# A change to a kernel

A Trainium2 kernel in Tile. Each change is traced through the code before it is run; then its result is given, and at the end why.

## The inputs

From the reference program:

~~~python
D_MODEL = 1024
BATCH = 1
SEQ = 1024
DEPTH = 2
DEC_BATCH = 1
DEC_SEQ = 64
PAST_LEN = 256
CHUNK = 64
N_MIXERS = 2
N_ATTN = (DEPTH + 1) // 2
N_HGRN = DEPTH // 2
N_HEADS = 16
N_KV = 4
HEAD_DIM = 64
GROUP = N_HEADS // N_KV
ROT_DIM = HEAD_DIM // 4
ROPE_THETA = 500000.0
WINDOW = 128
WIN_CHUNKS = WINDOW // CHUNK
Q_DIM = N_HEADS * HEAD_DIM
KV_DIM = N_KV * HEAD_DIM
HG_EXPAND = 128
HG_HEADS = D_MODEL // HG_EXPAND
HG_DK = HG_EXPAND
HG_DV = D_MODEL // HG_HEADS
HG_F = HG_HEADS * HG_DK
D_FF = 4 * D_MODEL
EPS = 1e-5
kernel_name = "hybrid_swa_sink_hgrn2_stream_step"
_drawn_inputs = setup_inputs
def setup_inputs(seed: int = 0) -> dict:
    key = jax.random.key(seed)
    ks = jax.random.split(key, 20)
    f32 = jnp.float32
    def nrm(k, shape, scale):
        return jax.random.normal(k, shape, f32) * scale
    cache_rows = min(WINDOW, PAST_LEN)
    return {
        "x_prompt": nrm(ks[0], (BATCH, SEQ, D_MODEL), 1.0),
        "x_sample": nrm(ks[1], (DEC_BATCH, DEC_SEQ, D_MODEL), 1.0),
        "cache_k": nrm(ks[2], (N_ATTN, DEC_BATCH, cache_rows, N_KV, HEAD_DIM), 1.0),
        "cache_v": nrm(ks[3], (N_ATTN, DEC_BATCH, cache_rows, N_KV, HEAD_DIM), 1.0),
        "state_s": nrm(ks[4], (N_HGRN, DEC_BATCH, HG_HEADS, HG_DK, HG_DV), 0.5),
        "mixer_norm": 1.0 + nrm(ks[5], (DEPTH, D_MODEL), 0.01),
        "mlp_norm": 1.0 + nrm(ks[6], (DEPTH, D_MODEL), 0.01),
        "attn_w_qkv": nrm(ks[7], (N_ATTN, D_MODEL, Q_DIM + 2 * KV_DIM), D_MODEL ** -0.5),
        "attn_w_o": nrm(ks[8], (N_ATTN, Q_DIM, D_MODEL), Q_DIM ** -0.5),
        "attn_sinks": nrm(ks[9], (N_ATTN, N_HEADS), 0.5),
        "hgrn_w_in": nrm(ks[10], (N_HGRN, D_MODEL, 2 * HG_F + 2 * D_MODEL), D_MODEL ** -0.5),
        "hgrn_lb": nrm(ks[11], (N_HGRN, HG_F), 1.0),
        "hgrn_out_norm": 1.0 + nrm(ks[12], (N_HGRN, HG_DV), 0.01),
        "hgrn_w_o": nrm(ks[13], (N_HGRN, D_MODEL, D_MODEL), D_MODEL ** -0.5),
        "mlp_w_up": nrm(ks[14], (DEPTH, D_MODEL, D_FF), D_MODEL ** -0.5),
        "mlp_w_down": nrm(ks[15], (DEPTH, D_FF, D_MODEL), D_FF ** -0.5),
        "final_norm": 1.0 + nrm(ks[16], (D_MODEL,), 0.01),
    }
def setup_inputs(seed=0):
    import zlib
    import numpy as np
    out = dict(_drawn_inputs(seed))
    spreads = {}
    factors = {'state_s': 7.595,
     'mixer_norm': 5.296,
     'mlp_norm': 4.599,
     'attn_sinks': 8.0,
     'hgrn_out_norm': 8.0,
     'final_norm': 5.687}
    for name, (base, spread) in spreads.items():
        noise = np.random.default_rng([zlib.crc32(name.encode()), seed]).standard_normal(out[name].shape)
        drawn = base * np.exp(spread * noise) if base else spread * noise
        out[name] = __import__('jax').numpy.asarray(drawn.astype(out[name].dtype))
    for name, factor in factors.items():
        out[name] = (out[name] * factor).astype(out[name].dtype)
    return out
~~~

## The kernel

This version passes the check below. Parts that the changes do not touch are left out, as marked.

~~~python
import math
from contextlib import ExitStack
import concourse.bass as bass
import concourse.tile as tile
from concourse import mybir
from concourse.masks import make_identity
F32 = mybir.dt.float32
F32R = mybir.dt.float32r
U8 = mybir.dt.uint8
BF16 = mybir.dt.bfloat16
AF = mybir.ActivationFunctionType
ALU = mybir.AluOpType
AX = mybir.AxisListType
PSUM = bass.MemoryType.PSUM
P = 128
D = 1024
KT = D // P
TP = 1024
TS = 64
T = TP + TS
CH64 = ((0, 384), (384, 384), (768, 320))
CH3 = ((0, 364), (364, 362), (726, 362))
CHF = ((0, 416), (416, 416), (832, 256))
NH = 16
NKV = 4
HD = 64
NF = 32
EPS = 1e-5
NLEV = 5
NA = 5
class Trunk:
    def __init__(self, ctx, tc, A, O):
        self.ctx, self.tc, self.nc, self.A, self.O = ctx, tc, tc.nc, A, O
        nc = self.nc
        self.cp = ctx.enter_context(tc.tile_pool(name="const", bufs=1))
        self.wp = ctx.enter_context(tc.tile_pool(name="weights", bufs=2))
        cp = self.cp
        nc.scalar.preload_act_table_set("natural_log_exp_and_others")
        self.xp = [None] * 4
        self.xh = [cp.tile([P, T], F32R, name=f"xh{k}") for k in range(KT)]
        self.xl = [cp.tile([P, T], F32R, name=f"xl{k}") for k in range(KT)]
        self.ident = cp.tile([P, P], F32, name="ident")
        self.ones = cp.tile([P, P], F32, name="ones")
        self.eps = cp.tile([P, 1], F32, name="eps")
        self.gains = cp.tile([P, 5, KT], F32, name="gains")
        nc.sync.dma_start(self.gains[:], A["gains"])
    def new_norm(self):
        self.due = {0, 1, 2}
        self.ss = self.rstd = self.cp.tile([P, T], F32, name="ss", tag="ss")
    def pair(self, p, dt=F32):
        return self.cp.tile([P, 2, T], dt, name=f"pair{p}", tag=f"pair{p}")
    def x(self, k):
        return self.xp[k // 2][:, k % 2, :]
    def consts(self):
        nc = self.nc
        make_identity(nc, self.ident[:])
        nc.vector.memset(self.ones[:], 1.0)
        nc.vector.memset(self.eps[:], EPS)
    def weight(self, src, n=8, into=None):
        nc = self.nc
        hi, lo = into or (self.wp.tile([P, 8, P], F32R, name=f"w{t}", tag=f"w{t}") for t in ("hi", "lo"))
        for a in range(0, n, 4):
            b = min(4, n - a)
            raw = self.wp.tile([P, 4, P], F32, name="raw", tag="raw", bufs=3)
            nc.sync.dma_start(raw[:, :b, :], src[:, a:a + b, :])
            nc.scalar.copy(hi[:, a:a + b, :], raw[:, :b, :])
            nc.vector.tensor_sub(lo[:, a:a + b, :], raw[:, :b, :], hi[:, a:a + b, :].bitcast(F32))
        return [(hi[:, k, :], lo[:, k, :]) for k in range(n)]
    def product(self, w, ins, c, ps=None):
        nc = self.nc
        s, n = self.CH[c]
        ps = ps or self.bank()
        last = len(ins) - 1
        for i, ((wh, wl), (ih, il)) in enumerate(zip(w, ins)):
            nc.tensor.matmul(ps[:, :n], wh, ih[:, s:s + n], start=i == 0, stop=False)
            nc.tensor.matmul(ps[:, :n], wh, il[:, s:s + n], start=False, stop=False)
            nc.tensor.matmul(ps[:, :n], wl, ih[:, s:s + n], start=False, stop=i == last)
        return ps[:, :n], s, n
    def scaled(self, c):
        if c in self.due:
            self.due.remove(c)
            self.norm_scale(c)
    def bank(self):
        return self.mm.tile([P, 512], F32, name="mm", tag="mm")
    def banks(self, ctx, name, n):
        self.mm = ctx.enter_context(self.tc.tile_pool(name=name, bufs=n, space=PSUM))
    def xin(self):
        return [(self.xh[k], self.xl[k]) for k in range(KT)]
    def scale_part(self, gi, k, c):
        nc = self.nc
        s, n = self.CH[c]
        x = self.x(k)[:, s:s + n]
        g = self.gains[:, gi, k:k + 1]
        nc.scalar.activation(self.xh[k][:, s:s + n], x, AF.Copy, scale=g)
        nc.vector.scalar_tensor_tensor(self.xl[k][:, s:s + n], x, g, self.xh[k][:, s:s + n].bitcast(F32),
                                       ALU.mult, ALU.subtract)
    def square_part(self, k, c, sq=None):
        nc = self.nc
        s, n = self.CH[c]
        x = self.x(k)[:, s:s + n]
        if k == 0:
            nc.scalar.activation(self.ss[:, s:s + n], x, AF.Square)
        else:
            sq = sq or self.small(n, k % 2)
            nc.scalar.activation(sq[:, :n], x, AF.Square)
            nc.vector.tensor_add(self.ss[:, s:s + n], self.ss[:, s:s + n], sq[:, :n])
    def small(self, n, i):
        if n <= 8:
            return self.wp.tile([P, 8], F32, name="s", tag=f"s{i}", bufs=1)
        if n <= 384:
            return self.wp.tile([P, 384], F32, name="n", tag=f"n{i}", bufs=1)
        return self.big.tile([P, 512], F32, name="m", tag=f"m{i}", bufs=1)
    def inv_root(self, out, ps, n, dim):
        nc = self.nc
        v, y = self.small(n, 0), self.small(n, 1)
        nc.scalar.activation(out, ps, AF.Ln, bias=self.eps[:, 0:1], scale=1.0 / dim)
        nc.vector.tensor_scalar(v[:, :n], ps, 1.0 / dim, EPS, ALU.mult, ALU.add)
        nc.scalar.activation(out, out, AF.Exp, scale=-0.5)
        nc.scalar.activation(y[:, :n], out, AF.Square)
        nc.vector.tensor_mul(y[:, :n], y[:, :n], v[:, :n])
        nc.vector.tensor_scalar(y[:, :n], y[:, :n], -0.5, 1.5, ALU.mult, ALU.add)
        nc.vector.tensor_mul(out, out, y[:, :n])
    def norm_scale(self, c):
        nc = self.nc
        s, n = self.CH[c]
        ps = self.bank()
        nc.tensor.matmul(ps[:, :n], self.ones[:], self.ss[:, s:s + n], start=True, stop=True)
        self.inv_root(self.rstd[:, s:s + n], ps[:, :n], n, D)
    def split(self, k, c):
        nc = self.nc
        s, n = self.CH[c]
        nc.scalar.copy(self.xh[k][:, s:s + n], self.x(k)[:, s:s + n])
        nc.vector.tensor_sub(self.xl[k][:, s:s + n], self.x(k)[:, s:s + n], self.xh[k][:, s:s + n].bitcast(F32))
    def attention(self):
        nc, tc, A, O = self.nc, self.tc, self.A, self.O
        with ExitStack() as ctx:
            ap = ctx.enter_context(tc.tile_pool(name="attn", bufs=1))
            self.banks(ctx, "mmA", 3)
            self.CH = CH64
            psA = ctx.enter_context(tc.tile_pool(name="psA", bufs=1, space=PSUM))
            self.xp = [self.pair(p) for p in range(4)]
            wv = [self.weight(A["w_qkv"][0])]
            for c, (s, n) in enumerate(self.CH):
                for h in range(4):
                    nc.sync.dma_start(self.xp[h][:, :, s:s + n], A["x"][:, 2 * h:2 * h + 2, s:s + n])
                if c == 0:
                    wv.append(self.weight(A["w_qkv"][1]))
            self.consts()
            self.new_norm()
            vt = ap.tile([P, 2, T], F32, name="vt", tag="qs", bufs=2)
            ps = []
            for c in range(3):
                for k in range(KT):
                    self.scale_part(0, k, c)
                for t in range(2):
                    b = psA.tile([P, 512], F32, name="v", tag=("sc", "pt")[c - 1], bufs=2) if c else None
                    ps.append(self.product(wv[t], self.xin(), c, b)[0])
            for c in range(3):
                for k in range(KT):
                    self.square_part(k, c, ap.tile([P, 384], F32, name="sq", tag=f"t{k % 3}"))
            for c, (s, n) in enumerate(self.CH):
                self.scaled(c)
                for t in range(2):
                    nc.vector.tensor_mul(vt[:, t, s:s + n], ps[2 * c + t], self.rstd[:, s:s + n])
            sink = ap.tile([P, 8], F32, name="sink")
            nsink = ap.tile([P, 8], F32, name="nsink")
            nc.sync.dma_start(sink[:], A["sinks"])
            nc.vector.tensor_scalar(nsink[:], sink[:], -1.0, None, ALU.mult)
            tab = self.pair(3)
            cr, sr = tab[:, 0, :], tab[:, 1, :]
            nc.sync.dma_start(tab[:], A["rope"])
            for c, (s, n) in enumerate(self.CH):
                nc.vector.tensor_mul(cr[:, s:s + n], cr[:, s:s + n], self.rstd[:, s:s + n])
                nc.vector.tensor_mul(sr[:, s:s + n], sr[:, s:s + n], self.rstd[:, s:s + n])
            vtok = ap.tile([P, 10, 256], F32, name="vtok")
            nc.vector.memset(vtok[0:64, 9, :], 0.0)
            nc.sync.dma_start(vtok[:, 8, :], A["cache_v"])
            ptts = self.cp.tile([P, T], F32, name="ptts", tag="ss")
            ptts = [ptts[:, 512 * i:512 * i + 512].rearrange("p (n t) -> p n t", t=P) for i in range(2)]
            pbuf = [ap.tile([P, 2, 256], F32, name=f"p{i}") for i in range(4)]
            for t in pbuf:
                nc.gpsimd.memset(t[:], 0.0)
            def values(t):
                nc.sync.dma_start(O["v"][t], vt[:, t, TP - 128:T])
                for b in range(0, 9, 4):
                    pt = psA.tile([P, 4, P], F32, name="pt", tag="pt", bufs=2)
                    if b < 8:
                        for i in range(4):
                            nc.tensor.transpose(pt[:, i, :], vt[:, t, (b + i) * P:(b + i + 1) * P], self.ident[:])
                        nc.scalar.copy(vtok[:, b:b + 4, t * P:(t + 1) * P], pt[:])
                    else:
                        nc.tensor.transpose(pt[:, 0, :], vt[:, t, T - P:T], self.ident[:])
                        nc.scalar.copy(vtok[64:, 9, t * P:(t + 1) * P], pt[64:, 0, :])
            kh = [ap.tile([P, 1216], F32R, name=f"kh{g}") for g in range(NKV)]
            kl = [ap.tile([P, 1216], F32R, name=f"kl{g}") for g in range(2)]
            for g in range(NKV):
                ck = ap.tile([P, P], F32, name="ck", tag=f"t{g % 2}")
                nc.sync.dma_start(ck[:], A["cache_k"][g])
                hb = (g % 2) * 64
                nc.scalar.copy(kh[g][:, T:], ck[:])
                nc.vector.tensor_sub(kl[g // 2][hb:hb + 64, T:], ck[hb:hb + 64, :],
                                     kh[g][hb:hb + 64, T:].bitcast(F32))
            def rope(pa, pb, split):
                wa, wb = self.weight(A["w_qkv"][pa]), self.weight(A["w_qkv"][pb])
                for c in range(3):
                    ps, s, n = self.product(wa, self.xin(), c)
                    t0 = ap.tile([P, 384], F32, name="t0", tag="t0")[:, :n]
                    t1 = ap.tile([P, 384], F32, name="t1", tag="t1")[:, :n]
# ... lines 209 to 212 left out
                    for half, (u, tab_, op) in enumerate(((t0, sr, ALU.subtract), (t1, cr, ALU.add))):
                        t2 = ap.tile([P, 384], F32, name="t2", tag="t2")[:, :n]
# ... lines 215 to 219 left out
            def split_k(half, u, s, n):
                nc.scalar.copy(khi[:, half, s:s + n], u)
                nc.vector.tensor_sub(klo[:, half, s:s + n], u, khi[:, half, s:s + n].bitcast(F32))
                if s + n == T:
                    nc.sync.dma_start(O["k"][half], u[:, TP - 128 - s:n])
            for i, _ in enumerate(rope(2, 3, split_k)):
                if i < 2:
                    values(i)
            for j in range(NKV):
                q = slice(32 * j, 32 * j + 32)
                for half in range(2):
                    r = 32 * half
                    hi, lo = (t[q, half, :].bitcast(F32) for t in (khi, klo))
                    nc.sync.dma_start(kh[j][r:r + 32, :T].bitcast(F32), hi)
                    nc.sync.dma_start(kh[j][64 + r:96 + r, :T].bitcast(F32), hi)
                    r += 64 * (j % 2)
                    nc.sync.dma_start(kl[j // 2][r:r + 32, :T].bitcast(F32), lo)
            def q_group(g, qs):
                qs += [ap.tile([P, 17, 2, 64], F32R, name="qs", tag="qs", bufs=2) for u in range(2 if g > 1 else 1)]
                if g < 2:
                    qs.append(self.cp.tile([P, 17, 2, 64], F32R, name="qs", tag=f"pair{g + 1}"))
                hb = 64 * (g % 2)
                def split_q(half, u, s, n):
                    hi = ap.tile([P, 384], F32R, name="rhi", tag="rhi", bufs=2)[:, :n]
                    lo = ap.tile([P, 384], F32R, name="rlo", tag="rlo", bufs=2)[:, :n]
                    nc.scalar.copy(hi, u)
                    nc.vector.tensor_sub(lo, u, hi.bitcast(F32))
                    for j in range(4):
                        for part, r in ((hi, hb), (lo, 64 - hb)):
                            src = part[32 * j:32 * j + 32, :].bitcast(F32).rearrange("p (c t) -> p c t", t=64)
                            r += 32 * half
                            dst = qs[j // 2][r:r + 32, s // 64:(s + n) // 64, j % 2, :].bitcast(F32)
                            (nc.gpsimd if g == 0 and r >= 64 else nc.sync).dma_start(dst, src)
                yield from rope(4 + 2 * g, 5 + 2 * g, split_q)
            def heads(g, qs):
                hb = 64 * (g % 2)
                lo64 = slice(hb, hb + 64)
                o = self.xp[g] = self.pair(g)
                def scores(m):
                    cs = (2 * m, 2 * m + 1) if m < 8 else (16,)
                    nu = 2 * len(cs)
                    nmax = ap.tile([P, 4], F32, name="nmax", tag="nmax", bufs=3)
                    den = ap.tile([P, 4], F32, name="den", tag="den", bufs=3)
                    es = ap.tile([P, 4], F32, name="es", tag="es", bufs=3)
                    sp = []
                    for i, c in enumerate(cs):
                        if c == 16:
                            k0, kn, off = TP, 192, 64
                        else:
                            w0 = max(0, c - 2)
                            k0, kn = w0 * 64, (c + 1 - w0) * 64
                            off = (192 if c % 2 == 0 else 256) - kn
                        ps = psA.tile([P, 2, 256], F32, name="sc", tag="sc", bufs=2)
                        for u in range(2):
                            st = qs[u][:, c, :, :].rearrange("p h t -> p (h t)")
                            nc.tensor.matmul(ps[:, u, :kn], st, kh[g][:, k0:k0 + kn], start=True, stop=False)
                            st = qs[u][lo64, c, :, :].rearrange("p h t -> p (h t)")
                            nc.tensor.matmul(ps[:, u, :kn], st, kl[g // 2][lo64, k0:k0 + kn], start=False, stop=True)
                        nc.vector.reduce_max(nmax[:, 2 * i:2 * i + 2], ps[:, :, :kn], axis=AX.X)
                        sp.append((ps, c, kn, off))
                    ni = len(cs)
                    ns = nsink[:, 2 * g:2 * g + 2]
                    sk = sink[:, 2 * g:2 * g + 2]
                    for i in range(ni):
                        nc.vector.scalar_tensor_tensor(nmax[:, 2 * i:2 * i + 2], nmax[:, 2 * i:2 * i + 2], -0.125, ns,
                                                       ALU.mult, ALU.min)
                        nc.vector.tensor_add(es[:, 2 * i:2 * i + 2], nmax[:, 2 * i:2 * i + 2], sk)
                    pts = []
                    for i, (ps, c, kn, off) in enumerate(sp):
                        pb = pbuf[2 * (off + kn == 256) + m % 2]
                        for u in range(2):
                            nc.scalar.activation(pb[:, u, off:off + kn], ps[:, u, :kn], AF.Exp,
                                                 bias=nmax[:, 2 * i + u:2 * i + u + 1], scale=0.125,
                                                 accum_out=den[:, 2 * i + u:2 * i + u + 1])
                        pts.append((pb, c))
                    nc.scalar.activation(es[:, :nu], es[:, :nu], AF.Exp)
                    nc.vector.tensor_add(den[:, :nu], den[:, :nu], es[:, :nu])
                    nc.vector.reciprocal(den[:, :nu], den[:, :nu])
                    return cs, ni, nu, den, pts
                def values_(cs, ni, nu, den, pbs):
                    pts = []
                    for i, (pb, c) in enumerate(pbs):
                        kts = [1] if c < 2 else [0, 1]
                        pt = psA.tile([P, 4, P], F32, name="pt", tag="pt", bufs=2)
                        for kt in kts:
                            for u in range(2):
                                nc.tensor.transpose(pt[:, 2 * kt + u, :], pb[:, u, kt * P:(kt + 1) * P], self.ident[:])
                        ptt = ptts[i]
                        nc.scalar.copy(ptt[:, 2 * kts[0]:, :], pt[:, 2 * kts[0]:, :])
                        pts.append((ptt, kts, c))
                    po = psA.tile([P, 4, 128], F32, name="po", tag="po")
                    for i, (ptt, kts, c) in enumerate(pts):
                        vb = (9, 8) if c == 16 else (c // 2 - 1, c // 2)
                        for u in range(2):
                            for kt in kts:
                                nc.tensor.matmul(po[:, 2 * i + u, :64], ptt[:, 2 * kt + u, :],
                                                 vtok[:, vb[kt], g * 64:g * 64 + 64], start=kt == kts[0], stop=kt == 1)
                    ob = ap.tile([P, 4, 64], F32, name="ob", tag="ob")
                    nc.vector.tensor_tensor(ob[:, :nu, :], po[:, :nu, :64],
                                            den[:, :nu].unsqueeze(2).to_broadcast([P, nu, 64]), ALU.mult)
                    pq = psA.tile([P, 4, 128], F32, name="pq", tag="po")
                    for i in range(ni):
                        nc.tensor.transpose(pq[:, i, :], ob[:, 2 * i:2 * i + 2, :].rearrange("p u d -> p (u d)"),
                                            self.ident[:])
                    for e in range(2):
                        t0 = cs[0] * 64
                        dst = o[:, e, t0:t0 + 64 * ni].rearrange("p (c t) -> p c t", t=64)
                        nc.scalar.copy(dst, pq[:, :ni, e * 64:e * 64 + 64])
                nxt = scores(0)
                for m in range(9):
                    cur, nxt = nxt, scores(m + 1) if m < 8 else None
                    yield
                    values_(*cur)
                    yield
            def drain(g):
                for _ in g:
                    pass
            def mixed(main, fill, num):
                acc = 0.0
                for _ in main:
                    acc += num
                    while acc >= 1.0:
                        acc -= 1.0
                        next(fill, None)
                drain(fill)
            qs = [[] for _ in range(NKV)]
# ... lines 346 to 351 left out
    def mix_out(self, wa, wb, res, gi):
        nc = self.nc
        def take(p):
            for k in (2 * p, 2 * p + 1):
                for c in range(3):
                    self.split(k, c)
            self.xp[p] = self.pair(p)
            nc.sync.dma_start(self.xp[p][:], res[:, 2 * p:2 * p + 2, :])
        def acc(w, ins, d, c):
            ps, s, n = self.product(w, ins, c)
            nc.vector.tensor_add(self.x(d)[:, s:s + n], self.x(d)[:, s:s + n], ps)
        ins = self.xin()
        for p in range(3):
            take(p)
        yield
        for d in range(NA):
            w = self.weight(wa[d], 6)
            for c in range(3):
                acc(w, ins[:6], d, c)
                yield
        take(3)
        for d in range(NA):
            if d % 4 == 0:
                w = self.weight(wb[:, 2 * d:min(2 * NA, 2 * d + 8), :], min(8, 2 * (NA - d)))
            for c in range(3):
                acc(w[2 * (d % 4):2 * (d % 4) + 2], ins[6:], d, c)
                if d == NA - 1:
                    yield
        for d in range(NA, KT):
            w = self.weight(wa[d])
            for c in range(3):
                acc(w, ins, d, c)
                yield
        self.new_norm()
        for k in range(KT + 1):
            for c in range(3):
                if k < KT:
                    self.scale_part(gi, k, c)
                if k:
                    self.square_part(k - 1, c)
    def recurrence(self):
        nc, tc, A, O = self.nc, self.tc, self.A, self.O
        with ExitStack() as ctx:
            hp = ctx.enter_context(tc.tile_pool(name="hgrn", bufs=1))
            self.banks(ctx, "mmB", 3)
            self.CH = CH64
            pb = ctx.enter_context(tc.tile_pool(name="psB", bufs=4, space=PSUM))
            def bank(shape):
                return pb.tile(shape, F32, name="pb", tag="pb")
            lb = hp.tile([P, 8], F32, name="lb")
            om = hp.tile([P, 8], F32, name="om")
            on = hp.tile([P, 1], F32, name="on")
            masks = hp.tile([P, 512], U8, name="masks")
            reset = hp.tile([P, T], BF16, name="reset")
            mf = hp.tile([P, 512], F32, name="mf", tag="tmp", bufs=2)
            nc.sync.dma_start(mf[:], A["masks"])
            nc.vector.tensor_copy(masks[:], mf[:])
            mlev = [masks[:, 64 * i:64 * i + 64] for i in range(NLEV + 1)]
            mdiag = masks[:, 384:]
            nc.sync.dma_start(on[:], A["out_norm"])
            nc.sync.dma_start(lb[:], A["lb"])
            nc.vector.memset(reset[:], 1.0)
            nc.vector.memset(reset[:].rearrange("p (c t) -> p c t", t=64)[:, :, 0:1], 0.0)
# ... lines 415 to 418 left out
            nc.vector.tensor_sub(lb[:], lb[:], lb[:])
            nc.vector.tensor_scalar(om[:], lb[:], -1.0, 1.0, ALU.mult, ALU.add)
            sct = [hp.tile([P, 9, P], F32, name=f"sct{i}") for i in range(1)]
            for t in sct:
                nc.gpsimd.memset(t[:], 0.0)
            for p in range(4):
                nc.sync.dma_start(self.xd[:, 2 * p:2 * p + 2, :], self.xp[p][:])
                self.xp[p] = None
            def sig(out, z, sign):
                nc.scalar.activation(out, z, AF.Exp, scale=-sign)
                nc.scalar.activation(out, out, AF.Ln, bias=1.0)
                nc.scalar.activation(out, out, AF.Exp, scale=-1.0)
            def proj(piece):
                w = self.weight(A["w_in"][piece])
                z = hp.tile([P, T], F32, name="z", tag="z", bufs=3)
                for c in range(3):
                    ps, s, n = self.product(w, self.xin(), c)
                    self.scaled(c)
                    nc.vector.tensor_mul(z[:, s:s + n], ps, self.rstd[:, s:s + n])
                return z
            def tmp():
                return hp.tile([P, T], F32, name="tmp", tag="tmp", bufs=2)
            def gates(h):
                r = {}
                z = proj(8 + h)
                r["f"] = f = hp.tile([P, T], F32, name="f", tag="f")
                bk = self.pair(3) if h % 2 else hp.tile([P, 2, T], F32, name="bk", tag="bk")
# ... lines 446 to 455 left out
                r["q"] = q = hp.tile([P, 9, 192], F32, name="q", tag="q", bufs=2)
# ... lines 457 to 465 left out
                r["v"] = v = hp.tile([P, 9, P], F32, name="v", tag="v", bufs=2)
                for b0 in range(0, 9, 4):
                    pt = pb.tile([P, 4, P], F32, name="pv", tag="pv", bufs=1)
# ... lines 469 to 481 left out
            def mix(h, r):
# ... lines 483 to 537 left out
                eb = hp.tile([P, 17], F32, name="eb", tag="eb", bufs=2)
# ... lines 539 to 560 left out
                kt = hp.tile([P, 9, P], F32, name="kt", tag="kt", bufs=1)
# ... lines 562 to 570 left out
                st = hp.tile([P, 11, P], F32, name="st", tag="st", bufs=1)
# ... lines 572 to 588 left out
            def tail(h, sc, v, q, st, g):
                p = h // 2
                if h % 2 == 0:
                    self.xp[p] = self.pair(p) if h < 6 else hp.tile([P, 2, T], F32, name="o", tag="bk")
                ov = self.x(h)
                for b0 in range(0, 9, 3):
                    po = bank([P, 3, P])
                    q2 = hp.tile([P, 3], F32, name="hss", tag="hss", bufs=2)
                    rows = P if b0 < 6 else 64
                    if b0 == 6:
                        nc.vector.memset(q2[64:, 2:3], 1.0)
                    for i in range(3):
                        n = b0 + i
                        cn = P if n < 8 else 64
                        r_ = slice(0, cn)
                        nc.tensor.matmul(po[r_, i, :], sc[r_, n, :cn], v[r_, n, :], start=True, stop=n == 0)
                        if n:
                            nc.tensor.matmul(po[r_, i, :], q[:, n, :cn], st[:, n, :],
                                             start=False, stop=True)
                        sq = self.wp.tile([P, 384], F32, name="hsq", tag="n1", bufs=1)[:, :P]
                        nc.scalar.activation(sq[r_, :], po[r_, i, :], AF.Square, accum_out=q2[r_, i:i + 1])
                    rs = hp.tile([P, 3], F32, name="hrs", tag="hrs", bufs=2)
                    self.inv_root(rs[:], q2[:], 3, P)
                    on_ = self.wp.tile([P, 384], F32, name="hon", tag="n0", bufs=1).rearrange("p (n t) -> p n t", t=P)
                    pt = po
                    for i in range(3):
                        n = b0 + i
                        cn = P if n < 8 else 64
                        r_ = slice(0, cn)
                        nc.scalar.activation(on_[r_, i, :], po[r_, i, :], AF.Copy, scale=rs[r_, i:i + 1])
                        nc.tensor.transpose(pt[:, i, :cn], on_[r_, i, :], self.ident[r_, :cn])
                    w = min(384, T - b0 * P)
                    c = slice(b0 * P, b0 * P + w)
                    nc.vector.tensor_mul(ov[:, c], pt[:].rearrange("p n t -> p (n t)")[:, :w], g[:, c])
            for h in range(8):
                r = gates(h)
                tail(h, *mix(h, r))
            for _ in self.mix_out(A["hw_oa"], A["hw_ob"], self.xd, 3):
                pass
    def mlp(self, layer, final):
        nc, tc, A = self.nc, self.tc, self.A
        with ExitStack() as ctx:
            hp = ctx.enter_context(tc.tile_pool(name="mlp", bufs=1))
            self.banks(ctx, f"mmC{layer}", 8)
            self.CH = CH3
            def up(t):
                w = self.weight(A["w_up"][layer, t])
                r = hp.tile([P, T], F32, name="r", tag="r", bufs=2)
                hh = hp.tile([P, T], F32R, name="hh", tag="hh", bufs=6)
                hl = hp.tile([P, T], F32R, name="hl", tag="hl", bufs=6)
                for c in range(3):
                    ps, s, n = self.product(w, self.xin(), c)
                    y = r[:, s:s + n]
                    self.scaled(c)
                    nc.vector.scalar_tensor_tensor(y, ps, 0.0, self.rstd[:, s:s + n], ALU.max, ALU.mult)
                    nc.scalar.activation(y, y, AF.Square)
                    nc.scalar.copy(hh[:, s:s + n], y)
                    nc.vector.tensor_sub(hl[:, s:s + n], y, hh[:, s:s + n].bitcast(F32))
                return hh, hl
            def down(j, hs, last):
                def acc(w, d, c):
                    ps, s, n = self.product(w, hs, c)
                    nc.vector.tensor_add(self.x(d)[:, s:s + n], self.x(d)[:, s:s + n], ps)
                if last:
                    self.new_norm()
                def part(dp):
                    return self.weight(A["w_down"][layer, j, dp])
                if last and final:
                    self.CH, self.big = CHF, hp
                    ws = [self.weight(A["w_down"][layer, j, dp],
                                      into=[t[dp][:, :D].rearrange("p (n t) -> p n t", t=P) for t in (self.xh, self.xl)])
                          for dp in range(4)]
                    for c in range(3):
                        s, n = self.CH[c]
                        for dp in range(4):
                            w = ws[dp]
                            for e in range(2):
                                d = 2 * dp + e
                                acc(w[4 * e:4 * e + 4], d, c)
                                self.square_part(d, c)
                        self.scaled(c)
                        for k in range(KT):
                            y = hp.tile([P, 416], F32, name="y", tag="y", bufs=6)
                            nc.vector.scalar_tensor_tensor(y[:, :n], self.x(k)[:, s:s + n], self.gains[:, 4, k:k + 1],
                                                           self.rstd[:, s:s + n], ALU.mult, ALU.mult)
                            nc.sync.dma_start(self.O["y"][:, k, s:s + n], y[:, :n])
                    return
                for dp in range(4):
                    w = part(dp)
                    for e in range(2):
                        d = 2 * dp + e
                        for c in range(3):
                            acc(w[4 * e:4 * e + 4], d, c)
                        if last:
                            for c in range(3):
                                self.scale_part(2, d, c)
                                if d:
                                    self.square_part(d - 1, c)
                if last:
                    for c in range(3):
                        self.square_part(KT - 1, c)
            pend = None
            for j in range(NF // 4):
                cur = [up(4 * j)]
                if pend:
                    down(*pend, False)
                cur += [up(4 * j + i) for i in range(1, 4)]
                pend = (j, cur)
            down(*pend, True)
    def run(self):
        self.attention()
        self.mlp(0, False)
        self.recurrence()
        self.mlp(1, True)
_PERM = list(range(0, 8)) + list(range(16, 40)) + list(range(8, 16)) + list(range(40, 64))
def _masks():
    import numpy as np
    m = np.zeros((P, 512), np.float32)
    s = np.arange(P)
    for lev in range(NLEV + 1):
        h = 32 >> lev
        for c in range(64):
            seg = c // h
            m[:, lev * 64 + c] = (s // (2 * h) == seg) & (s % (2 * h) < h)
    m[:, 384:] = np.eye(P)
    return m
def _rope():
    import numpy as np
    pos = np.concatenate([np.arange(TP), 256 + np.arange(TS)]).astype(np.float32)
    inv = (500000.0 ** (-(np.arange(8, dtype=np.float64) * 2.0) / 16.0)).astype(np.float32)
    ang = (pos[:, None] * inv[None, :]).astype(np.float32).astype(np.float64)
    c = np.ones((32, T), np.float32)
    s = np.zeros((32, T), np.float32)
    c[:8] = np.cos(ang).T
    s[:8] = np.sin(ang).T
    return np.stack([np.tile(c, (4, 1)), np.tile(s, (4, 1))], axis=1)
def _pieces(w, cols):
    import numpy as np
    w = w[:, cols]
    k, n = w.shape
    return np.ascontiguousarray(w.reshape(k // P, P, n // P, P).transpose(2, 1, 0, 3))
def _wo(w):
    import numpy as np
    p = w.reshape(KT, P, KT, P).transpose(2, 1, 0, 3)
    b = p[:NA, :, 6:, :].transpose(1, 0, 2, 3).reshape(P, 2 * NA, P)
    return np.ascontiguousarray(p), np.ascontiguousarray(b)
# ... lines 735 to 768 left out
OUTS = {"y": (P, KT, T), "k": (2, P, 192), "v": (2, P, 192), "s": (8, P, 2, P), "tail": (2, 64, 256)}
# ... lines 770 to 776 left out
    ks = np.concatenate([tail[0], k[128:]])
# ... lines 778 to 782 left out
def build(tc, A, O, xd):
    nc = tc.nc
    with ExitStack() as ctx:
        t = Trunk(ctx, tc, A, O)
        t.xd = xd
        t.nc.gpsimd.dma_start(O["tail"], A["tail"])
        t.run()
def kernel(**inputs):
# ... lines 791 to 795 left out
    A = {k: nc.dram_tensor("in_" + k, a.shape, mybir.dt.from_np(a.dtype), kind="ExternalInput").ap()
         for k, a in arrays.items()}
    O = {k: nc.dram_tensor("out_" + k, s, F32, kind="ExternalOutput").ap() for k, s in OUTS.items()}
    xd = nc.dram_tensor("x_keep", (P, KT, T), F32, kind="Internal").ap()
# ... lines 800 to 804 left out
~~~

## The check

Each version is built for the chip and then run in the instruction-level simulator with its race detector on. The run must end, and the outputs must be finite and agree with the reference within bounds. A version can fail by a data race, a semaphore race, a deadlock, NaN or inf, wrong values, a read of memory that it has not written, or a refusal by the build. The simulator fills memory that was never written with NaN and refuses most reads of bytes that still belong to an earlier tile. Tile gives a tile its slot at its first write; tiles of one tag take their slots in the order in which the code first writes them, while other ready work may be reordered; a deadlock over slots is found when the kernel is built.

## Change 1, to the kernel above

~~~diff
--- before.py
+++ after.py
@@ -176,8 +176,8 @@
             nc.vector.memset(vtok[0:64, 9, :], 0.0)
             nc.sync.dma_start(vtok[:, 8, :], A["cache_v"])
             ptts = self.cp.tile([P, T], F32, name="ptts", tag="ss")
-            ptts = [ptts[:, 512 * i:512 * i + 512].rearrange("p (n t) -> p n t", t=P) for i in range(2)]
-            pbuf = [ap.tile([P, 2, 256], F32, name=f"p{i}") for i in range(4)]
+            ptts = [ptts[:, 384 * u:384 * u + 384].rearrange("p (n t) -> p n t", t=P) for u in range(2)]
+            pbuf = [ap.tile([P, 2, 384], F32, name=f"p{i}") for i in range(2)]
             for t in pbuf:
                 nc.gpsimd.memset(t[:], 0.0)
             def values(t):
@@ -263,12 +263,9 @@
                     es = ap.tile([P, 4], F32, name="es", tag="es", bufs=3)
                     sp = []
                     for i, c in enumerate(cs):
-                        if c == 16:
-                            k0, kn, off = TP, 192, 64
-                        else:
-                            w0 = max(0, c - 2)
-                            k0, kn = w0 * 64, (c + 1 - w0) * 64
-                            off = (192 if c % 2 == 0 else 256) - kn
+                        w0 = max(0, c - 2)
+                        k0, kn = (TP, 192) if c == 16 else (w0 * 64, (c + 1 - w0) * 64)
+                        off = 192 if c == 16 else 192 * (i + 1) - kn
                         ps = psA.tile([P, 2, 256], F32, name="sc", tag="sc", bufs=2)
                         for u in range(2):
                             st = qs[u][:, c, :, :].rearrange("p h t -> p (h t)")
@@ -284,36 +281,36 @@
                         nc.vector.scalar_tensor_tensor(nmax[:, 2 * i:2 * i + 2], nmax[:, 2 * i:2 * i + 2], -0.125, ns,
                                                        ALU.mult, ALU.min)
                         nc.vector.tensor_add(es[:, 2 * i:2 * i + 2], nmax[:, 2 * i:2 * i + 2], sk)
-                    pts = []
+                    pb = pbuf[m % 2]
                     for i, (ps, c, kn, off) in enumerate(sp):
-                        pb = pbuf[2 * (off + kn == 256) + m % 2]
                         for u in range(2):
                             nc.scalar.activation(pb[:, u, off:off + kn], ps[:, u, :kn], AF.Exp,
                                                  bias=nmax[:, 2 * i + u:2 * i + u + 1], scale=0.125,
                                                  accum_out=den[:, 2 * i + u:2 * i + u + 1])
-                        pts.append((pb, c))
                     nc.scalar.activation(es[:, :nu], es[:, :nu], AF.Exp)
                     nc.vector.tensor_add(den[:, :nu], den[:, :nu], es[:, :nu])
                     nc.vector.reciprocal(den[:, :nu], den[:, :nu])
-                    return cs, ni, nu, den, pts
-                def values_(cs, ni, nu, den, pbs):
-                    pts = []
-                    for i, (pb, c) in enumerate(pbs):
-                        kts = [1] if c < 2 else [0, 1]
+                    return m, cs, ni, nu, den, pb
+                def values_(m, cs, ni, nu, den, pb):
+                    kts = range(0 if 0 < m < 8 else 1, 3)
+                    for u in range(2):
                         pt = psA.tile([P, 4, P], F32, name="pt", tag="pt", bufs=2)
                         for kt in kts:
-                            for u in range(2):
-                                nc.tensor.transpose(pt[:, 2 * kt + u, :], pb[:, u, kt * P:(kt + 1) * P], self.ident[:])
-                        ptt = ptts[i]
-                        nc.scalar.copy(ptt[:, 2 * kts[0]:, :], pt[:, 2 * kts[0]:, :])
-                        pts.append((ptt, kts, c))
+                            nc.tensor.transpose(pt[:, kt, :], pb[:, u, kt * P:(kt + 1) * P], self.ident[:])
+                        nc.scalar.copy(ptts[u][:, kts[0]:, :], pt[:, kts[0]:3, :])
                     po = psA.tile([P, 4, 128], F32, name="po", tag="po")
-                    for i, (ptt, kts, c) in enumerate(pts):
-                        vb = (9, 8) if c == 16 else (c // 2 - 1, c // 2)
+                    full, lo_, hi_ = slice(0, P), slice(0, 64), slice(64, P)
+                    if m < 8:
+                        even, odd = [(0, m - 1, full), (1, m, lo_)], [(1, m - 1, hi_), (2, m, full)]
+                        terms = [even, odd] if m else [even[1:], odd[1:]]
+                    else:
+                        terms = [[(1, 9, hi_), (2, 8, full)]]
+                    for i, ts in enumerate(terms):
                         for u in range(2):
-                            for kt in kts:
-                                nc.tensor.matmul(po[:, 2 * i + u, :64], ptt[:, 2 * kt + u, :],
-                                                 vtok[:, vb[kt], g * 64:g * 64 + 64], start=kt == kts[0], stop=kt == 1)
+                            for kt, vb, r in ts:
+                                nc.tensor.matmul(po[:, 2 * i + u, :64], ptts[u][r, kt, :],
+                                                 vtok[r, vb, g * 64:g * 64 + 64],
+                                                 start=kt == ts[0][0], stop=kt == ts[-1][0])
                     ob = ap.tile([P, 4, 64], F32, name="ob", tag="ob")
                     nc.vector.tensor_tensor(ob[:, :nu, :], po[:, :nu, :64],
                                             den[:, :nu].unsqueeze(2).to_broadcast([P, nu, 64]), ALU.mult)
~~~

### Trace

1. The diff, hunk by hunk.
- Hunk 1: `ptts` becomes two views of 384 columns (3 blocks of 128) in the `ss` tile, indexed by `u`. `pbuf` goes from four [P,2,256] tiles to two [P,2,384] tiles.
- Hunk 2: `off` becomes `192*(i+1) - kn`, or 192 for c=16. `k0` and `kn` are unchanged.
- Hunk 3a: one `pb = pbuf[m % 2]` serves both chunks of a trip, and `scores` also returns `m`.
- Hunk 3b: `values_` makes one `pt` tile (tag `pt`, bufs 2) per `u`, transposes blocks `kts`, and copies them to `ptts[u]`.
- Hunk 3c: the `po` matmuls are driven by `terms`, some on 64-partition slices `lo_` or `hi_` of `ptts` and `vtok`.

2. Space and bounds. `pbuf` was 4×2048 = 8192 B per partition and is now 2×3072 = 6144 B, so SBUF use shrinks. `ptts` ends at column 768, within T=1088. `pt` keeps [P,4,P], and the tags `sc`, `pt`, `po` keep their bufs, so the PSUM total is unchanged. The largest `off+kn` is 384, which equals the width.

3. Writes into `pb`.
- m=0: c=0 has kn=64, off=128, columns 128:192, keys 0:64. c=1 has kn=128, off=256, columns 256:384, keys 0:128.
- m=3: c=6 has k0=256, kn=192, off=0, columns 0:192, keys 256:448. c=7 has k0=320, off=192, columns 192:384, keys 320:512.
- m=8: c=16 has off=192, columns 192:384, holding 64 sample keys and then 128 cache keys.

The two chunks never overlap. All columns are first written by `nc.gpsimd.memset(t[:], 0.0)`, so no transpose reads unwritten bytes.

4. Do the terms pair columns with the right value rows? For m=3, block 0 (columns 0:128) holds keys 256:384, which is `vtok` block 2 = m-1, full. Block 1 rows 0:64 hold keys 384:448, block m, `lo_`. Block 1 rows 64:128 hold keys 320:384, the upper half of block m-1, `hi_`. Block 2 holds keys 384:512, block m, full.
For m=0, `even[1:]` is (1,0,`lo_`), columns 128:192 against tokens 0:64. `odd[1:]` is (2,0,full), tokens 0:128.
For m=8, (1,9,`hi_`) pairs the sample keys with `vtok[64:, 9, ...]`, which `values` writes from `pt[64:, 0, :]`, tokens T-64:T. (2,8,full) pairs with `cache_v`. Every index agrees.

5. Stale columns. From group g=1 on, `pbuf[0]` at m=0 still holds old probabilities in columns 0:128 and 192:256. Block 0 is not transposed (`kts` = 1,2), and rows `hi_` of block 1 appear in no term. At m=8, columns 128:192 are left over from m=6 and become rows `lo_` of block 1, which are unused. The stale values are finite and never reach a product.

6. Reuse of `pbuf[m % 2]` across the lookahead. The code order is scores(0), scores(1), values_(0), scores(2), values_(1). scores(m+2) is traced after values_(m), so Tile sees a write after read on the same tile and places a wait. The last trip is scores(8), values_(7), values_(8). The driver that starts the next group is left out (lines 346 to 351).

7. `pt` and `ptts`. The copy reads `pt[:, kts[0]:3, :]`, which is exactly the set of blocks transposed, and slot 3 is never read. The shapes agree: 3 blocks for 0<m<8, 2 otherwise. The terms at m=0 and m=8 use only kt 1 and 2, both copied on that trip. The transposes are fp32, full 128×128, and do not accumulate. `ptts[u]` is rewritten by ScalarE after the previous trip's matmul reads, through tracked dependencies on one tile.

8. Accumulation flags. `kt` differs within each term list, so `start` falls on the first matmul and `stop` on the last. A one-term list gets both. The loops finish each group (i,u) before the next `start`, and the Trainium skill, "PSUM — Partial Sum Buffer", says a start clears bits and not data. Finished columns therefore survive until `ob` reads `po[:, :nu, :64]`. With nu=4 all four slots are written, and with nu=2 at m=8 slots 0 and 1 are written.

9. Operand legality. `ptts[u][r, kt, :]` and `vtok[r, vb, ...]` share `r`, so both start at partition 0 or both at 64. The output has 128 partitions from partition 0. Both operands are fp32 in SBUF. The Trainium skill, "TensorE: Matmul & The Clock Gate", allows row positions 0/32/64/96 matching the operands' start partition, and these slices satisfy that.

10. Row tiles into one bank. `po` is [P,4,128] fp32 = 2048 B, a single bank, and every matmul covers all four quadrants. The TensorE sequence for m=1, as (rows, slot):
- i=0: (full,0), (0:64,0), (full,1), (0:64,1)
- i=1: (64:128,2), (full,2), (64:128,3), (full,3)

The fourth matmul uses array rows 0:64 and writes `po[:, 1, :64]`. The fifth uses rows 64:128 and writes `po[:, 2, :64]`. They are neighbours in the queue, both have K=64, they sit in different row tiles of the same tiling, and they write the same bank and quadrants.

11. Does anything separate them? Their columns are disjoint, so there is no data dependency. Both read `ptts`, written by copies that precede the whole group, and the fifth reads `ptts[0]`, whose copy was already awaited by the first matmul. No new semaphore wait falls between them. Tile gives two TensorE instructions queue order only, and names writes from different row tiles into one bank as the case it leaves unguarded. Matmuls start and end in program order, but different row groups run concurrently, a few nanoseconds apart. The Trainium skill, "PSUM — Partial Sum Buffer", states that different row tiles must not access one bank at once, that software must synchronise them, and that the collision error appears at four or more columns. These writes are 64 columns wide.

12. Could the same pattern already exist in the passing code? In `scores`, the `lo64` matmul alternates with full-row matmuls, and one `hb` holds for a whole group, so a `sc` bank never receives two disjoint row tiles. The old `po` matmuls were all full-row. The pair in step 10 is new with hunk 3c.

13. Other trips. m=0 runs (0:64), (0:64), (full), (full), and m=8 runs (64:128), (full), (64:128), (full). Each uses one half-tile only, so neither has a disjoint pair. Trips m=1 to 7 each contain the pair once, in all four groups, 28 times in total. The scheduler could slip score matmuls in between on some trips, but nothing forces that, and no wait results from it.

14. Weighing. Space, indices, stale data, flags and slot use all close, so the arithmetic matches the reference. The open fault is the unsynchronised pair of `po` writes from rows 0:64 and rows 64:128 into one bank, first met at g=0, m=1. It follows from the printed lines and is not tied to a left-out part. The forecast is a PSUM bank conflict reported as a race. A refusal at build for the same pair is less likely, and a pass remains possible if the detector accepts queue order there.

Verdict before the run: it fails with a data race (chance of passing: 27 in 100).

### Result

The version failed with a data race.

~~~text
PsumBankConflict: PSUM bank conflict (core 0): PE WRITE(po_1191) and the earlier PE WRITE(po_1191) both use PSUM bank 7, partitions 0-31, and nothing orders them: the earlier instruction is PE instruction #532 and engine PE is only synchronized with PE instructions through #518. PSUM collision: two Tensor Engine matmuls from different row tiles (stationary operands at SBUF partitions 0 and 64, tiling mode 64x128) write the same PSUM bank quadrant (partitions 0-127 and 0-127) without ordering. The PE array runs different row tiles of one tiling mode concurrently; on trn2 this is NRT error 1004 (PSUM_COLLISION) at 4 or more fp32 columns per matmul and silently wrong sums at 1-2 columns.
Prior Instruction I-1195 :  PE Matmult out=[dt.float32@po_1191_set+128:[[512, 128], [1, 64]]] in=[dt.float32@vtok_455_set+256:[[2560, 64], [1, 64]], dt.float32@ptts_458_set+512:[[1088, 64], [1, 128]]] start_tensor_calc=False stop_tensor_calc=True tile_size=(64, 128) tile_position=(0, 0) 
Current Instruction I-1196 :  PE Matmult out=[dt.float32@po_1191_set+256:[[512, 128], [1, 64]]] in=[dt.float32@vtok_455_set+163840:[[2560, 64], [1, 64]], dt.float32@ptts_458_set+69760:[[1088, 64], [1, 128]]] start_tensor_calc=True stop_tensor_calc=False tile_size=(64, 128) tile_position=(64, 0) 
~~~

## Trying a fix

Steps 10 and 11 found this: I-1195 is the `lo_` term at m=1, slot 1 (offset 128), and I-1196 the `hi_` term, slot 2 (offset 256), both in bank 7. The chunks need separate `po` tiles; taking them in turn from the one slot adds no bank.

~~~diff
--- before.py
+++ after.py
@@ -299,5 +299,5 @@
                             nc.tensor.transpose(pt[:, kt, :], pb[:, u, kt * P:(kt + 1) * P], self.ident[:])
                         nc.scalar.copy(ptts[u][:, kts[0]:, :], pt[:, kts[0]:3, :])
-                    po = psA.tile([P, 4, 128], F32, name="po", tag="po")
+                    ob = ap.tile([P, 4, 64], F32, name="ob", tag="ob")
                     full, lo_, hi_ = slice(0, P), slice(0, 64), slice(64, P)
                     if m < 8:
@@ -307,12 +307,13 @@
                         terms = [[(1, 9, hi_), (2, 8, full)]]
                     for i, ts in enumerate(terms):
+                        po = psA.tile([P, 4, 128], F32, name="po", tag="po")
                         for u in range(2):
                             for kt, vb, r in ts:
-                                nc.tensor.matmul(po[:, 2 * i + u, :64], ptts[u][r, kt, :],
+                                nc.tensor.matmul(po[:, u, :64], ptts[u][r, kt, :],
                                                  vtok[r, vb, g * 64:g * 64 + 64],
                                                  start=kt == ts[0][0], stop=kt == ts[-1][0])
-                    ob = ap.tile([P, 4, 64], F32, name="ob", tag="ob")
-                    nc.vector.tensor_tensor(ob[:, :nu, :], po[:, :nu, :64],
-                                            den[:, :nu].unsqueeze(2).to_broadcast([P, nu, 64]), ALU.mult)
+                        nc.vector.tensor_tensor(ob[:, 2 * i:2 * i + 2, :], po[:, :2, :64],
+                                                den[:, 2 * i:2 * i + 2].unsqueeze(2).to_broadcast([P, 2, 64]),
+                                                ALU.mult)
                     pq = psA.tile([P, 4, 128], F32, name="pq", tag="po")
                     for i in range(ni):
~~~

The odd chunk's `po` can be written only after VectorE has read the even chunk's, and that read waits for all its matmuls, so row tiles 0 and 64 are ordered. The later `pq` and the next trip's `po` wait likewise. PSUM stays at eight banks, and `ob` fills two slots per chunk, at m=8 just two. A slot cycle is unlikely, since each read needs only earlier matmuls and `den`. A hidden fault in other trips is the remaining risk. Chance of passing: 90 in 100.

The patched version passed the check.

The run confirms that the build accepts the slot order and the check finds no conflict (not run on a chip). The patch cures the fault: odd matmuls wait for VectorE's read of the even tile, giving up that overlap. "The chunks need separate `po` tiles" is too strong: full-row operands with the unwanted rows zeroed would also do. "each read needs only earlier matmuls and `den`" omits `ob`'s slot, which waits for the previous trip's transposes.

## Why change 1 failed

The rule is the one that step 11 cites and the message repeats: different row tiles of one tiling mode must not write one bank and quadrant unsynchronised. On a chip, 64 columns are enough for the error (not run on a chip). Before the change, every `po` matmul took all 128 rows. The half-row `lo64` matmuls in `scores` were protected because `hb` is fixed for a group and each `sc` tile belongs to one group.

The trace in hindsight. Steps 10 and 11 decided it. Step 12's "a `sc` bank never receives two disjoint row tiles" is too wide: it holds within a group, while groups with `hb` 0 and 64 take turns in the same two `sc` slots, with the reads of the earlier tile in between. The first result settles the doubts of step 14: the detector does not accept queue order, and the build did not refuse. Whether other matmuls were scheduled between the pair, which step 13 left open, the message does not say, since it gives a queue number only for the earlier one. That run stopped there. The patched version keeps the layout and the terms of steps 3 to 5, and its outputs agreed with the reference. Step 6 named the left-out group driver, and step 4 took the column order of `cache_v` and `cache_k` from left-out layout code.

To carry over. When a change slices matmul operands into different row tiles, such as partitions 0:64 and 64:128, list the TensorE sequence per PSUM bank and check whether two row tiles of one tiling mode write the same bank and quadrant with no wait between them; disjoint columns do not protect them.
